# A change to a kernel

A Trainium2 kernel in raw Bass. Each change is traced through the code before it is run; then its result is given, and at the end why.

## The inputs

From the reference program:

~~~python
D_MODEL = 1024
BATCH = 1
SEQ = 256
DEPTH = 2
HEAD_DIM = 64
MIX_WIDTH = D_MODEL
DIFF_WIDTH = MIX_WIDTH // 2
DIFF_HEADS = DIFF_WIDTH // (2 * HEAD_DIM)
SWA_WIDTH = MIX_WIDTH - DIFF_WIDTH
SWA_Q_HEADS = SWA_WIDTH // HEAD_DIM
SWA_KV_HEADS = 2
SWA_GROUP = SWA_Q_HEADS // SWA_KV_HEADS
WINDOW = 128
BLOCK = 128
D_FF = ((8 * D_MODEL // 3 + 127) // 128) * 128
ROPE_THETA = 10000.0
ALPHA = (2.0 * DEPTH) ** 0.25
BETA = (8.0 * DEPTH) ** -0.25
LN_EPS = 1e-5
RMS_EPS = 1e-5
DQ = DIFF_HEADS * 2 * HEAD_DIM
DK = DIFF_HEADS * 2 * HEAD_DIM
DV = DIFF_HEADS * 2 * HEAD_DIM
SQ = SWA_Q_HEADS * HEAD_DIM
SK = SWA_KV_HEADS * HEAD_DIM
SV = SWA_KV_HEADS * HEAD_DIM
IN_COLS = DQ + DK + DV + SQ + SK + SV
CHUNK = 64
D_A = D_MODEL // 2
S5_H = 16
S5_G = D_A // S5_H
S5_P = 64
DT_MIN = 1e-3
DT_MAX = 1e-1
D_B = D_MODEL - D_A
POOL_WINDOWS = (2, 4, 8, 16)
POOL_GROUPS = len(POOL_WINDOWS)
POOL_C = D_B // POOL_GROUPS
SB_HEADS = 16
SB_HEAD_DIM = D_MODEL // SB_HEADS
TOP_K = 2
def setup_inputs(seed=0):
    out = dict(first_inputs(seed))
    for name, value in second_inputs(seed + 1).items():
        if name != "x":
            out[name + "_2"] = value
    return out
def setup_inputs(seed=0):
    import zlib
    import numpy as np
    out = dict(_drawn_inputs(seed))
    spreads = {}
    factors = {'swa_sink': 8.0,
     's5_lambda_re_2': 8.0,
     's5_b_im_2': 2.894,
     's5_c_re_2': 2.69,
     's5_c_im_2': 3.368,
     'ln_ffn_g_2': 3.963}
    for name, (base, spread) in spreads.items():
        noise = np.random.default_rng([zlib.crc32(name.encode()), seed]).standard_normal(out[name].shape)
        drawn = base * np.exp(spread * noise) if base else spread * noise
        out[name] = jnp.asarray(drawn.astype(out[name].dtype))
    for name, factor in factors.items():
        out[name] = (out[name] * factor).astype(out[name].dtype)
    return out
~~~

## The kernel

This version passes the check below. Parts that the changes do not touch are left out, as marked.

~~~python
import math
from contextlib import ExitStack, contextmanager
import numpy as np
import concourse.bass as bass
from concourse import mybir
ALU = mybir.AluOpType
ACT = mybir.ActivationFunctionType
F32 = mybir.dt.float32
F32R = mybir.dt.float32r
I32 = mybir.dt.int32
AX_X = mybir.AxisListType.X
P = 128
T = 256
TT = T // P
D = 1024
KD = D // P
# ... lines 17 to 19 left out
FF_STEPS = D_FF // HALF
# ... lines 21 to 25 left out
HD = 64
# ... lines 27 to 35 left out
FF_PEELED = 3
FF_ROUNDS = (FF_STEPS - 2 - FF_PEELED) // 2
# ... lines 38 to 58 left out
SLOTS = 64
# ... lines 60 to 74 left out
XT_LO_AT = STREAM_AT + 4 * (2 * RAW * UNIT + TT * D + KD * T)
HT_AT = XT_LO_AT + 4 * (KD * T + 2 * TT * HALF)
GATE_AT = XT_LO_AT + 4 * KD * T
X_AT = STREAM_AT + 4 * 2 * RAW * UNIT
C_FREQ, C_TIME, C_PAR, C_END = 0, 32, 96, 98
class Tally:
    def __init__(self, engine):
        self.engine, self.n, self.term = engine, {}, {}
    def __call__(self, sem, k=1):
        self.n[id(sem)] = self.n.get(id(sem), 0) + k
        return self.n[id(sem)] + self.term.get(id(sem), 0)
    def ahead(self, sem, k):
        return self.n.get(id(sem), 0) + k + self.term.get(id(sem), 0)
    @contextmanager
    def loop(self, rounds, per_round):
        start = {id(s): self.n.get(id(s), 0) for s, _ in per_round}
        before = dict(self.n)
        with self.engine.Fori(0, rounds) as i:
            self.term = {id(s): i * k for s, k in per_round}
            yield i
        for s, k in per_round:
            assert self.n.get(id(s), 0) - start[id(s)] == k, (s, k, self.n.get(id(s), 0) - start[id(s)])
            self.n[id(s)] = start[id(s)] + rounds * k
        for key, n in self.n.items():
            assert key in start or n == before.get(key), "a semaphore waited for, but not named"
        self.term = {}
def program(nc, a, out):
    with ExitStack() as ctx:
        def sb(name, shape, dt=F32):
            return ctx.enter_context(nc.sbuf_tensor(name, shape, dt))
        def bank(name):
            return ctx.enter_context(nc.psum_tensor(name, [P, 512], F32))
        def sem(name):
            return ctx.enter_context(nc.semaphore(name))
        extra = sb("extra", [P, 2 * UNIT])
# ... lines 110 to 117 stand in the diff
        ht_lo = sb("ht_lo", [P, 2, T], F32R)
        ln_gb = sb("ln_gb", [P, 2, D])
        ident_first = sb("ident", [P, P])
        stats = sb("stats", [P, TT, 2, 6])
        moments = sb("moments", [P, TT, 2])
        rstd = sb("rstd", [P, TT, 1])
        minus_half = sb("minus_half", [P, 4])
        cst = sb("cst", [P, C_END])
        masks = sb("masks", [P, 2 * TT * HD + TT * T])
        rope = masks[:, 0:2 * TT * HD].rearrange("p (a t d) -> p a t d", a=2, t=TT)
        swa_mask = masks[:, 2 * TT * HD:2 * TT * HD + TT * T].rearrange("p (t c) -> p t c", t=TT)
        causal = sb("causal", [P, P + 1])
        gates = sb("gates", [P, TT, N_EXPERTS])
        small = sb("small", [P, 320])
        params = sb("params", [P, 1064])
        pool_w = sb("pool_w", [P, 4, P])
        rw_hi = sb("rw_hi", [P, KD, N_EXPERTS], F32R)
        rw_lo = sb("rw_lo", [P, KD, N_EXPERTS], F32R)
        before = sb("before", [P, N_EXPERTS, N_EXPERTS])
        half_pi = sb("half_pi", [P, 1])
        position = sb("position", [P, TT], I32)
# ... lines 139 to 147 left out
        overflow = sb("overflow", [P, 1], I32)
        late_far = sb("late_far", [P, P + 2], F32R)
        ident_r = nc.alloc_sbuf_tensor_at("ident_r", [P, P], F32R, offset=IDENT_AT)
        ident = ident_r[:, :].bitcast(F32)
        swa_far = nc.alloc_sbuf_tensor_at("swa_far", [P, TT, T], F32R, offset=MASKS_AT + 8 * TT * HD)
        causal_far = nc.alloc_sbuf_tensor_at("causal_far", [P, P + 2], F32R, offset=CAUSAL_AT)
        y_pair, h_pair = ([ctx.enter_context(nc.psum_tensor(name, [P, TT, 512], F32)) for name in names]
                          for names in (("y0", "y1"), ("hh",)))
# ... lines 156 to 163 stand in the diff
        unit_used = sem("unit_used")
        const_loaded = sem("const_loaded")
        const_made = sem("const_made")
        before_made = sem("before_made")
        ident_made = sem("ident_made")
        masks_ready = sem("masks_ready")
        gb_loaded = sem("gb_loaded")
        x_loaded = [sem(f"x_loaded{t}") for t in range(TT)]
# ... lines 172 to 177 stand in the diff
        ht_lo_ready = sem("ht_lo_ready")
        var_ready = sem("var_ready")
        rstd_ready = sem("rstd_ready")
        x_ready = sem("x_ready")
        x_turned = sem("x_turned")
        xt_hi_ready = sem("xt_hi_ready")
        xt_lo_ready = sem("xt_lo_ready")
        tile_taken = sem("tile_taken")
        dve_link = sem("dve_link")
# ... lines 187 to 202 left out
        pt_ready = sem("pt_ready")
# ... lines 204 to 303 left out
        def _(sp):
            def units(at):
                return a["units"][bass.ds(at, 1)].rearrange("o p c -> (o p) c")
            def load_split(q, row):
                sp.dma_start(raw[q % RAW][:, :], a["units"][row]).then_inc(unit_loaded[q % RAW], 32)
# ... lines 309 to 320 left out
            def load_experts(l):
                q = BEFORE_MOE[l]
                for part in range(2):
                    sp.wait_ge(unit_used, q - 5 + part)
                    for k in (2, 3):
                        load_wide(l, k, (part,))
                for k, free in ((4, q - 2), (5, q - 2), (6, q - 1), (7, q), (8, q)):
                    sp.wait_ge(unit_used, free)
# ... lines 329 to 332 left out
            def load_rounds(first, last):
                with sp.Fori(0, last - first) as i:
                    for s in range(RAW):
                        sp.wait_ge(unit_used, (i + first - 1) * RAW + s + 1)
                        sp.dma_start(raw[s][:, :], units((i + first) * RAW + s)).then_inc(unit_loaded[s], 32)
# ... lines 338 to 341 left out
            for q in range(rounds * RAW, BEFORE_MOE[0]):
# ... lines 343 to 345 left out
                sp.wait_ge(unit_used, q - RAW + 1)
                load_split(q, q)
            load_experts(0)
            for q in range(BEFORE_MOE[0], BEFORE_MOE[1]):
# ... lines 350 to 357 left out
                else:
                    sp.wait_ge(unit_used, q - RAW + 1)
# ... lines 360 to 387 left out
        wt2 = carve(work, 2048, 2, 2, 3 * P)
# ... lines 389 to 393 left out
        after = carve(work, 8192 + 8 * ROW, 2, ROW)
# ... lines 395 to 458 left out
        turned = carve(work, 6144, 4, 2 * SLOTS)
# ... lines 460 to 473 left out
        def _(pool):
# ... lines 475 to 478 left out
            def load(dst, src, to=const_loaded):
                pool.dma_start(dst, src, allow_slow_non_contiguous=True).then_inc(to, 16)
# ... lines 481 to 491 left out
            pool.wait_ge(unit_loaded[2], 32)
# ... lines 493 to 579 left out
        def _(pe):
            seen = Tally(pe)
            n = [0]
            def unit(k):
                s = n[0] % RAW
                n[0] += 1
                pe.wait_ge(lo_ready, seen(lo_ready))
                return [w[s][:, :].rearrange("p (k c) -> p k c", k=k) for w in (hi, lo)]
# ... lines 588 to 601 left out
            def turn_x(t, ready=x_ready):
                if ready is None and t == 1:
                    pe.wait_ge(x_loaded[1], 16)
                for b in range(2):
                    if ready is not None:
                        pe.wait_ge(ready, seen(ready))
                    turn_block(t, b, b, x)
            def turn_pair(r, get):
# ... lines 610 to 616 left out
            def first_tile(banks, half=None, second=lambda: turn_x(1)):
                w = []
                for u in range(2):
                    w.append(unit(4))
                    pe.wait_ge(xt_lo_ready, seen(xt_lo_ready))
                    mm = four(banks[0][:, :], w[u], u, 0, second if u == 1 else None)
                if half is not None:
                    mm.then_inc(half, 1)
                for u in range(2):
                    pe.wait_ge(xt_lo_ready, seen(xt_lo_ready))
                    four(banks[1][:, :], w[u], u, 1).then_inc(unit_used, 1)
            def tile(banks, half=None, middle=None, between=None, late=None):
                for u in range(2):
                    if u == 1 and middle is not None:
                        middle()
                    w = unit(4)
                    for t in range(TT):
                        if u == 0 and t == 1 and between is not None:
                            between()
                        if u == 1 and t == 1 and late is not None:
                            late()
                        mm = four(banks[t][:, :], w, u, t)
# ... lines 639 to 644 stand in the diff
                    for k in range(KD):
                        mm = mm3(pe, banks[t][:, 0:256], xt_part(k, t), (w[0][:, k], w[1][:, k]), k == 0, k == KD - 1)
                mm.then_inc(unit_used, 1)
            def output(halves, cols):
                w = []
                def part(t, at):
                    h_, c = divmod(at, 2)
                    if t == 0:
                        w.append(unit(4))
                    mm = four(y_bank[t][cols[c]][:, :], w[at], halves[h_], t, first=h_ == 0, last=h_ == 1)
                    if t == 1:
                        mm.then_inc(unit_used, 1)
# ... lines 657 to 664 left out
            def turn_h(p=False, tiles=TT):
                if p:
                    pe.wait_ge(p_loaded, seen(p_loaded, 16))
                else:
                    pe.wait_ge(h_ready, seen(h_ready, tiles))
# ... lines 670 to 673 left out
                mm.then_inc(h_turned, 1)
            def turn_half(t, bank_):
                pe.wait_ge(h_ready, seen(h_ready))
                for k in range(2):
                    mm = pe.transpose(bank_[:, k * P:(k + 1) * P], h[:, t, k * P:(k + 1) * P], ident[:, :])
                mm.then_inc(h_turned, 1)
# ... lines 680 to 685 left out
            def down(first, last):
                w = unit(2)
                pe.wait_ge(ht_lo_ready, seen(ht_lo_ready))
                for t in range(TT):
                    for c in range(2):
                        mm = half_down(w, t, c, first, last)
                        if t == 0 and last:
                            mm.then_inc(y_half, 1)
                mm.then_inc(unit_used, 1)
# ... lines 695 to 717 left out
                        mm = pe.transpose(turn_bank[1][:, q * P:(q + 1) * P],
                                          b_w[:, ri, q].rearrange("p k f -> p (k f)"), ident[:, :])
                    mm.then_inc(win_turned, 1)
            def gated(ready, beside=None):
                peeled = FF_PEELED if beside is None else FF_STEPS - 2
                def step(j):
                    if beside is not None:
# ... lines 725 to 730 stand in the diff
                    down(j == 1, False)
                    if beside is not None:
                        beside(j, 2)
                    turn_h()
                first_tile(h_bank, half=first_half, second=lambda: turn_x(1, ready=ready))
# ... lines 736 to 742 stand in the diff
                else:
                    beside(FF_STEPS - 1, 0)
                gate_up = []
                for u in range(2):
                    gate_up.append(unit(4))
                    mm = four(h_bank[0][:, :], gate_up[u], u, 0)
                mm.then_inc(first_half, 1)
                before = unit(2)
                pe.wait_ge(ht_lo_ready, seen(ht_lo_ready))
# ... lines 752 to 755 left out
                final = unit(2)
                pe.wait_ge(ht_lo_ready, seen(ht_lo_ready))
                for c in range(2):
                    half_down(final, 0, c, False, True).then_inc(y_half, 1)
                for u in range(2):
                    four(h_bank[1][:, :], gate_up[u], u, 1).then_inc(unit_used, 1)
                half_down(before, 1, 1, False, False).then_inc(unit_used, 1)
                turn_half(1, h_bank[0])
                if beside is not None:
                    pe.wait_ge(win_copied, 8)
                turn_x(0)
                pe.wait_ge(ht_lo_ready, seen(ht_lo_ready))
                half_down(final, 1, 0, False, True).then_inc(y_half, 1)
                half_down(final, 1, 1, False, True).then_inc(unit_used, 1)
            def hybrid(l):
# ... lines 771 to 789 left out
                def turn(i):
                    if i == 0:
                        pe.wait_ge(col_ready, seen.ahead(col_ready, 2))
# ... lines 793 to 802 left out
                def pv(i):
# ... lines 804 to 806 left out
                    if i < 8 or t == 0:
                        pe.wait_ge(pt_ready, seen(pt_ready))
# ... lines 809 to 812 left out
                    for c in range(1 if i < 8 else 2):
                        if i < 8:
                            cols = slice((i // 2) * P, (i // 2 + 1) * P)
                            dst = y_bank[t][0][:, cols]
                        else:
                            head = 2 * ((i - 8) // 2) + c
                            dst = y_bank[t][0][:, head * HD:(head + 1) * HD]
                            kv = head // (SWA_Q // 2)
                            cols = slice(512 + kv * HD, 512 + (kv + 1) * HD)
# ... lines 822 to 876 left out
            def stick_breaking():
# ... lines 878 to 896 left out
                def turn(p):
# ... lines 898 to 902 left out
                def pv(p):
                    if p == 0:
                        pe.wait_ge(tile_taken, seen(tile_taken, 2 * TT))
                    pe.wait_ge(pt_ready, seen(pt_ready))
# ... lines 907 to 944 left out
            def s5_and_pool():
                first_tile([y_bank[t][0] for t in range(TT)])
                w_u = [unit(4) for _ in range(2)]
                def features(m):
                    if m >= 2:
                        pe.wait_ge(u_ready, m - 1)
                    dst = y_bank[m % 2][1][:, (m // 2) * T:(m // 2 + 1) * T]
                    for u in range(2):
# ... lines 953 to 955 left out
                        if m == 3 and u == 0:
                            mm.then_inc(unit_used, 1)
# ... lines 958 to 970 left out
                def window_means():
                    pe.wait_ge(row_ready, seen(row_ready, TT))
                    pe.wait_ge(pool_loaded, 16 * 2)
                    for g in range(4):
# ... lines 975 to 978 left out
                        if g == 0:
                            mm.then_inc(unit_used, 1)
# ... lines 981 to 991 left out
                def outputs(c):
                    if c >= 2:
                        pe.wait_ge(y_read, c - 1)
                    dst = turn_bank[c % 2]
# ... lines 996 to 1040 left out
                pool_part(1, 0).then_inc(unit_used, 1)
                pool_part(1, 1).then_inc(unit_used, 2)
# ... lines 1043 to 1050 left out
                four(y_bank[1][0][:, :], w[0], 0, 1, first=False, last=True).then_inc(unit_used, 1)
                turn_x(0)
                four(y_bank[1][1][:, :], w[1], 0, 1, first=False, last=True).then_inc(unit_used, 1)
# ... lines 1054 to 1062 left out
            def before_experts(l):
# ... lines 1064 to 1084 left out
                for u in range(2):
                    four(y_bank[1][0][:, :], w[u], u, 1, meanwhile=turn_scores if u == 0 else None).then_inc(unit_used, 1)
# ... lines 1087 to 1089 left out
                mm.then_inc(unit_used, 1)
# ... lines 1091 to 1100 left out
                mm.then_inc(unit_used, 1)
# ... lines 1102 to 1107 left out
                pe.wait_ge(xe_ready[l], seen.ahead(xe_ready[l], 1))
# ... lines 1109 to 1128 left out
            def gathered_experts(l):
# ... lines 1130 to 1182 left out
                def pair(n_):
# ... lines 1184 to 1204 left out
                    if gathering:
                        pe.wait_ge(xe_ready[l], seen.ahead(xe_ready[l], 1))
# ... lines 1207 to 1271 left out
            for l in range(DEPTH):
                gated(None if l == 0 else x_ready)
                hybrid(l)
                gated(x_ready, beside=s5_weights if l == DEPTH - 1 else None)
# ... lines 1276 to 1282 left out
        def _(act):
# ... lines 1284 to 1289 left out
            def split(times=1):
                for _ in range(times):
                    r = n[0] % RAW
                    act.wait_ge(unit_loaded[r], seen(unit_loaded[r], 32))
                    act.activation(hi[r][:, :], raw[r][:, :], ACT.Copy).then_inc(hi_ready, 1)
# ... lines 1295 to 1297 left out
            def stage_done(units):
                seen(unit_used, base[0] + units - seen.n.get(id(unit_used), 0))
                base[0] += units
            def wait_units(k):
                act.wait_ge(unit_used, base[0] + k)
            def gated(aside=(), beside=None):
                def silu(t):
                    act.activation(gate_act[:, t], h_bank[t][:, 0:HALF], ACT.Silu).then_inc(gate_ready, 1)
                def silus():
                    act.wait_ge(first_half, seen(first_half))
                    silu(0)
                    act.wait_ge(unit_used, seen.ahead(unit_used, 2))
                    silu(1)
                def high_h():
# ... lines 1312 to 1326 stand in the diff
                split_to(3)
# ... lines 1328 to 1358 stand in the diff
                wait_units(FF_UNITS - 2)
                silu(1)
# ... lines 1361 to 1366 stand in the diff
                act.activation(xt_hi[:, 4 * b:4 * b + 4, t * P:(t + 1) * P],
                               turn_bank[bank_][:, :].rearrange("p (k t) -> p k t", k=4), ACT.Copy)\
                    .then_inc(xt_hi_ready, 1)
            def high_xt(t):
                for b in range(2):
                    high_block(t, b, b)
            def turned_rows(dsts, scale=1.0):
                for r, dst in enumerate(dsts):
                    act.wait_ge(row_turned, seen(row_turned))
                    act.activation(dst, turn_bank[r % 2][:, :].rearrange("p (m t) -> p m t", m=2), ACT.Copy, scale=scale)\
# ... lines 1377 to 1389 left out
            def hybrid(l):
# ... lines 1391 to 1412 left out
                def copies(i):
                    act.wait_ge(prob_turned, 16 * l + i + 1)
                    n_ = T if i < 8 else 2 * T
                    act.activation(pt1[:, i % 2, 0:n_], turn_bank[i % 2][:, 0:n_], ACT.Copy).then_inc(pt_ready, 1)
# ... lines 1417 to 1433 left out
            def stick_breaking():
# ... lines 1435 to 1438 left out
                def sigmoids(p):
                    b = p % 2
                    act.wait_ge(scores_ready, seen(scores_ready))
                    if p >= 2:
                        act.wait_ge(w_ready, p - 1)
                    act.activation(left[:, b], score[0][:, :, 0:ROW], ACT.Sigmoid, scale=-SCALE).then_inc(left_ready, 1)
                    if p >= 2:
                        act.wait_ge(prob_turned, base + p - 1)
# ... lines 1447 to 1453 stand in the diff
                                   y_bank[b // 2][b % 2][:, :].rearrange("p (k t) -> p k t", k=2), ACT.Copy)\
                        .then_inc(xt_hi_ready, 1)
                for j in range(6):
                    split_to(2 * j + 4)
                    if 1 <= j <= 4:
                        dst = (qt2, kt2)[(j - 1) // 2]
                        k = 4 * ((j - 1) % 2)
                        turned_rows([dst[:, k + 2 * r:k + 2 * r + 2] for r in range(2)])
# ... lines 1462 to 1477 left out
            def s5_parameters():
                act.activation(rw_hi[:, :, :], router_w, ACT.Copy).then_inc(rw_hi_ready, 1)
# ... lines 1480 to 1515 left out
            def s5_and_pool():
# ... lines 1517 to 1519 left out
                for t in range(TT):
                    act.activation(ab_row[t], y_bank[t][0][:, :], ACT.Copy).then_inc(row_ready, 1)
                split_to(7)
                def features(m):
                    act.wait_ge(u_done, m + 1)
                    src = y_bank[m % 2][1][:, (m // 2) * T:(m // 2 + 1) * T].rearrange("p (n j) -> p j n", j=CHUNK)
                    act.activation(u_p[:, m], src, ACT.Copy).then_inc(u_copied, 1)
# ... lines 1527 to 1536 left out
                for b in range(2):
                    act.activation(pooled_t[:, 2 * b:2 * b + 2, :], y_bank[b][0][:, :].rearrange("p (g t) -> p g t", g=2),
                                   ACT.Copy).then_inc(pooled_ready, 1)
# ... lines 1540 to 1552 left out
                def high(c):
                    act.wait_ge(s5_dve, seen(s5_dve))
                    act.activation(xt_hi[:, c, :], y5[:, c], ACT.Copy).then_inc(xt_hi_ready, 1)
# ... lines 1556 to 1582 left out
            def before_experts(l):
# ... lines 1584 to 1588 left out
                act.activation(x_high[:, :, :], x[:, :, :], ACT.Copy).then_inc(x_high_ready, 1)
# ... lines 1590 to 1595 left out
                act.wait_ge(h_turned, seen(h_turned))
                act.activation(ht_hi[:, :, :].rearrange("p k t -> p (k t)"), turn_bank[0][:, :], ACT.Copy)\
                    .then_inc(ht_hi_ready, 1)
# ... lines 1599 to 1620 left out
            def gathered_experts(l):
                def pair(n_):
                    p, next_, gathering = n_ % 2, n_ < PAIRS - 1, n_ < GATHERING
                    act.wait_ge(gate_done[l], seen(gate_done[l]))
                    act.activation(silu, h_bank[0][:, :], ACT.Silu).then_inc(silu_ready[l], 1)
# ... lines 1626 to 1628 left out
                    act.activation(turned.rearrange("p k s -> p (k s)"), h_bank[0][:, :], ACT.Copy).then_inc(turned_ready[l], 1)
                    if gathering:
                        copy_xe(l, n_ // 2 + 1, 2 * p + 1, turn_bank[0])
                    for c, src in enumerate((h_bank[1], turn_bank[1])):
                        act.wait_ge(down_done[l], seen(down_done[l]))
                        act.activation(ye_hi[:, c, :], src[:, :], ACT.Copy).then_inc(ye_high[l], 1)
# ... lines 1635 to 1676 left out
        def _(dve):
# ... lines 1678 to 1683 left out
            def split(times=1):
                for _ in range(times):
                    r = n[0] % RAW
                    dve.wait_ge(hi_ready, seen(hi_ready))
                    dve.tensor_tensor(lo[r][:, :], raw[r][:, :], hi[r][:, :].bitcast(F32), ALU.subtract)\
                        .then_inc(lo_ready, 1)
# ... lines 1690 to 1692 left out
            def wait_units(k):
                dve.wait_ge(unit_used, base[0] + k)
            def low_h():
                dve.wait_ge(ht_hi_ready, seen(ht_hi_ready))
                dve.tensor_tensor(ht_lo[:, :, :].rearrange("p k t -> p (k t)"), turn_bank[0][:, :],
                                  ht_hi[:, :, :].bitcast(F32).rearrange("p k t -> p (k t)"), ALU.subtract)\
                    .then_inc(ht_lo_ready, 1)
            def low_half(t, bank_):
                dve.wait_ge(ht_hi_ready, seen(ht_hi_ready))
                at = (slice(None), slice(None), slice(t * P, (t + 1) * P))
                dve.tensor_tensor(ht_lo[at], bank_[:, 0:2 * P].rearrange("p (k c) -> p k c", k=2), ht_hi[at].bitcast(F32),
                                  ALU.subtract).then_inc(ht_lo_ready, 1)
            def gated(k, aside=(), looped=True):
# ... lines 1706 to 1717 stand in the diff
                split_to(3)
                product(1)
                split_to(4)
# ... lines 1721 to 1736 stand in the diff
                product(0)
                low_half(0, turn_bank[0])
                split_to(FF_UNITS + 2)
                norm_tile(0, k, 2 * ALPHA, 4 * LN_EPS, x_ready, [lambda: dve.wait_ge(y_half, seen(y_half))] * 2)
                product(1)
                low_half(1, h_bank[0])
                low_xt(0)
# ... lines 1744 to 1746 left out
            def matrix_norm(k, units, cols=(0, 1)):
                norm_tile(0, k, ALPHA, LN_EPS, x_ready, [lambda: dve.wait_ge(y_half, seen(y_half))] * 2, cols)
                low_xt(0)
                norm_tile(1, k, ALPHA, LN_EPS, x_ready, [lambda: wait_units(units - 1), lambda: wait_units(units)], cols)
                base[0] += units
            def norm_tile(t, k, coef, eps, done, waits, cols=(0, 1)):
                for n_, c in enumerate(cols):
                    waits[n_]()
                    v = x[:, t, c * 512:(c + 1) * 512]
                    dve.scalar_tensor_tensor(out=v, in0=v, scalar=coef, in1=y_bank[t][c][:, :],
                                             op0=ALU.mult, op1=ALU.add).then_inc(dve_link, 1)
# ... lines 1758 to 1761 left out
                dve.tensor_scalar(moments[:, t, 1:2], moments[:, t, 1:2], eps, None, ALU.add).then_inc(var_ready, 1)
                dve.wait_ge(var_ready, seen(var_ready))
                dve.wait_ge(gb_loaded, 32 * (k + 1))
                link(dve.scalar_tensor_tensor(out=x[:, t, :], in0=x[:, t, :], scalar=moments[:, t, 0:1],
                                              in1=ln_gb[:, 0, :], op0=ALU.subtract, op1=ALU.mult))
                dve.wait_ge(rstd_ready, seen(rstd_ready))
                for c in range(2):
                    v = x[:, t, c * 512:(c + 1) * 512]
                    dve.scalar_tensor_tensor(out=v, in0=v, scalar=rstd[:, t, 0:1], in1=ln_gb[:, 1, c * 512:(c + 1) * 512],
                                             op0=ALU.mult, op1=ALU.add).then_inc(done, 1)
            def low_block(t, b, bank_):
                dve.wait_ge(xt_hi_ready, seen(xt_hi_ready))
                at = (slice(None), slice(4 * b, 4 * b + 4), slice(t * P, (t + 1) * P))
                dve.tensor_tensor(xt_lo[at], turn_bank[bank_][:, :].rearrange("p (k t) -> p k t", k=4),
                                  xt_hi[at].bitcast(F32), ALU.subtract).then_inc(xt_lo_ready, 1)
# ... lines 1777 to 1785 left out
            def make_lambda():
# ... lines 1787 to 1791 left out
                dve.tensor_reduce(lam_e, prod, AX_X, ALU.add).then_inc(lam_sums, 1)
# ... lines 1793 to 1834 left out
            def hybrid(l):
# ... lines 1836 to 1868 left out
                def combine(i):
# ... lines 1870 to 1876 left out
                    dve.scalar_tensor_tensor(out=p1[:, b], in0=e1[:, b, 1], scalar=ratio[:, b], in1=e1[:, b, 0],
                                             op0=ALU.mult, op1=ALU.add).then_inc(prob_ready, 1)
# ... lines 1879 to 1887 left out
                def sum_squares(t):
                    dve.wait_ge(mix_squared, TT * l + t + 1)
                    dve.tensor_reduce(ssq[:, t], heads(rot[:, t]), AX_X, ALU.add).then_inc(squares, 1)
# ... lines 1891 to 1923 left out
                dve.tensor_tensor(sink_e, neg_swa, rows, ALU.add).then_inc(sink_ready, 1)
# ... lines 1925 to 1940 left out
            def stick_breaking():
# ... lines 1942 to 1954 left out
                def low_bank(b):
                    dve.wait_ge(xt_hi_ready, seen(xt_hi_ready))
                    dve.tensor_tensor(xt_lo[:, 2 * b:2 * b + 2, :],
                                      y_bank[b // 2][b % 2][:, :].rearrange("p (k t) -> p k t", k=2),
                                      xt_hi[:, 2 * b:2 * b + 2, :].bitcast(F32), ALU.subtract).then_inc(xt_lo_ready, 1)
# ... lines 1960 to 2004 left out
            def s5_powers():
                def product(dst, left, right, op, n_):
                    dve.tensor_tensor(pow_tmp[:, 0, 0:n_], left[0], left[1], ALU.mult).then_inc(dve_link, 1)
                    dve.tensor_tensor(pow_tmp[:, 1, 0:n_], right[0], right[1], ALU.mult).then_inc(dve_link, 1)
                    dve.wait_ge(dve_link, seen(dve_link, 2))
                    link(dve.tensor_tensor(dst, pow_tmp[:, 0, 0:n_], pow_tmp[:, 1, 0:n_], op))
# ... lines 2011 to 2023 left out
            def s5_angles():
# ... lines 2025 to 2028 left out
                dve.tensor_tensor(trig[:, 0], trig[:, 0], trig[:, 1], ALU.subtract).then_inc(turns_ready, 1)
            def out_weights(k):
# ... lines 2031 to 2038 left out
                for g in range(2):
                    r, cols = slice(P5 * g, P5 * g + P5), slice(H5 * g, H5 * g + H5)
                    dve.tensor_tensor(c_w[r, k, 0, :, cols], c_tmp[r, 0, 0], c_tmp[r, 1, 1], ALU.subtract).then_inc(dve_link, 1)
# ... lines 2042 to 2049 left out
            def in_weights(c):
# ... lines 2051 to 2059 left out
                for g in range(2):
                    r, cols = slice(P5 * g, P5 * g + P5), slice(H5 * g, H5 * g + H5)
                    dve.tensor_tensor(b_w[r, 0, :, :, cols], b_tmp[r, 0], b_tmp[r, 1], ALU.subtract).then_inc(dve_link, 1)
# ... lines 2063 to 2072 left out
            def s5_and_pool():
# ... lines 2074 to 2086 left out
                def gelu(c, part):
                    if part == 0:
                        dve.wait_ge(y_part, c + 1)
                        dve.scalar_tensor_tensor(out=y5[:, c], in0=u_p[:, c].rearrange("p j n -> p (j n)"),
                                                 scalar=d_skip[:, c:c + 1], in1=turn_bank[c % 2][:, 0:T],
                                                 op0=ALU.mult, op1=ALU.add).then_inc(y_read, 1)
                    elif part == 1:
                        dve.wait_ge(s5_act, seen(s5_act))
                        dve.scalar_tensor_tensor(out=g1[c % 2], in0=g1[c % 2], scalar=1.0 / 0.044715, in1=y5[:, c],
                                                 op0=ALU.add, op1=ALU.mult).then_inc(s5_dve, 1)
# ... lines 2097 to 2103 left out
                def scan(c, between=((), (), (), ())):
# ... lines 2105 to 2118 left out
                    dve.tensor_tensor(m5[:, 0, 0], m5[:, 0, 0], m5[:, 1, 1], ALU.add).then_inc(dve_link, 1)
                    dve.tensor_tensor(m5[:, 0, 1], m5[:, 0, 1], m5[:, 1, 0], ALU.subtract).then_inc(dve_link, 1)
# ... lines 2121 to 2133 left out
                    dve.tensor_tensor(s[:, 0], m5[:, 0, 0], m5[:, 1, 1], ALU.subtract).then_inc(dve_link, 1)
                    dve.tensor_tensor(s[:, 1], m5[:, 0, 1], m5[:, 1, 0], ALU.add).then_inc(st_ready, 1)
# ... lines 2136 to 2168 left out
            def before_experts(l):
# ... lines 2170 to 2178 left out
                dve.tensor_tensor(r_sel, turned_s, bias, ALU.add).then_inc(dve_link, 1)
# ... lines 2180 to 2218 left out
                dve.tensor_scalar(slot_of, h_bank[0][:, 0:TT * N_EXPERTS].rearrange("p (t e) -> p t e", t=TT), ELSEWHERE,
                                  None, ALU.add).then_inc(dve_link, 1)
# ... lines 2221 to 2225 left out
                dve.tensor_tensor(x_low[:, :, :], x[:, :, :], x_high.bitcast(F32), ALU.subtract).then_inc(x_low_ready, 1)
# ... lines 2227 to 2250 left out
            def add_half(t, c):
                v = x[:, t, c * 512:(c + 1) * 512]
                dve.tensor_tensor(v, v, y_bank[t][c][:, :], ALU.add).then_inc(dve_link, 1)
# ... lines 2254 to 2256 left out
            def variance(t):
                dve.wait_ge(dve_link, seen(dve_link, 0))
                link(dve.bn_aggr(moments[:, t, :], stats[:, t].rearrange("p c s -> p (c s)")))
                dve.tensor_scalar(moments[:, t, 1:2], moments[:, t, 1:2], LN_EPS, None, ALU.add).then_inc(var_ready, 1)
                dve.wait_ge(var_ready, seen(var_ready))
            def apply_norm(t, done):
# ... lines 2263 to 2265 left out
                for c in range(2):
                    v = x[:, t, c * 512:(c + 1) * 512]
                    dve.scalar_tensor_tensor(out=v, in0=v, scalar=rstd[:, t, 0:1], in1=ln_gb[:, 1, c * 512:(c + 1) * 512],
                                             op0=ALU.mult, op1=ALU.add).then_inc(done, 1)
# ... lines 2270 to 2273 left out
            def mix_parts(l):
                for t in range(TT):
                    dve.scalar_tensor_tensor(out=x[:, t, :], in0=x_low[:, t, :].bitcast(F32), scalar=ALPHA, in1=ple_gate[:, t, :],
                                             op0=ALU.mult, op1=ALU.add).then_inc(x_rebuilt, 1)
                dve.wait_ge(x_rebuilt, TT * (l + 1))
                for t in range(TT):
                    dve.scalar_tensor_tensor(out=x[:, t, :], in0=x_high[:, t, :].bitcast(F32), scalar=ALPHA, in1=x[:, t, :],
                                             op0=ALU.mult, op1=ALU.add).then_inc(x_mixed, 1)
            def mix_input():
                for t in range(TT):
                    dve.scalar_tensor_tensor(out=x[:, t, :], in0=x[:, t, :], scalar=ALPHA, in1=ple_gate[:, t, :],
                                             op0=ALU.mult, op1=ALU.add).then_inc(x_mixed, 1)
# ... lines 2286 to 2491 left out
~~~

## The check

Each version is built for the chip and then run in the instruction-level simulator with its race detector on. The run must end, and the outputs must be finite and agree with the reference within bounds. A version can fail by a data race, a semaphore race, a deadlock, NaN or inf, wrong values, a read of memory that it has not written, or a refusal by the build. The simulator fills memory that was never written with NaN and refuses most reads of bytes that still belong to an earlier tile.

## Change 1, to the kernel above

~~~diff
--- before.py
+++ after.py
@@ -110,8 +110,8 @@
         raw = [sb(f"raw{i}", [P, UNIT]) for i in range(RAW)]
         hi = [sb(f"w_hi{i}", [P, UNIT], F32R) for i in range(RAW)]
         x = sb("x_rows", [P, TT, D])
-        xt_hi = sb("xt_hi", [P, KD, T], F32R)
-        xt_lo = sb("xt_lo", [P, KD, T], F32R)
+        xt_both = sb("xt_both", [P, 2, KD, T], F32R)
+        xt_hi, xt_lo = xt_both[:, 0], xt_both[:, 1]
         gate_h = sb("gate_h", [P, 2, TT, HALF])
         gate_act, h = gate_h[:, 0], gate_h[:, 1]
         ht_hi = sb("ht_hi", [P, 2, T], F32R)
@@ -156,8 +156,8 @@
         y_bank = [[y_pair[c][:, t, :] for c in range(2)] for t in range(TT)]
         h_bank = [h_pair[0][:, t, :] for t in range(TT)]
         score = [h_pair[0], y_pair[1]]
-        turn_pair = ctx.enter_context(nc.psum_tensor("turn", [P, TT, 512], F32))
-        turn_bank = [turn_pair[:, t, :] for t in range(TT)]
+        turn_both = ctx.enter_context(nc.psum_tensor("turn", [P, TT, 512], F32))
+        turn_bank = [turn_both[:, t, :] for t in range(TT)]
         unit_loaded = [sem(f"unit_loaded{i}") for i in range(RAW)]
         hi_ready = sem("hi_ready")
         lo_ready = sem("lo_ready")
@@ -172,6 +172,8 @@
         first_half = sem("first_half")
         y_half = sem("y_half")
         gate_ready = sem("gate_ready")
+        gate_summed = sem("gate_summed")
+        lows_copied = sem("lows_copied")
         h_ready = sem("h_ready")
         h_turned = sem("h_turned")
         ht_hi_ready = sem("ht_hi_ready")
@@ -639,6 +641,19 @@
                         if t == 0 and u == 1 and half is not None:
                             mm.then_inc(half, 1)
                     mm.then_inc(unit_used, 1)
+            def turned_tile(up_free):
+                for u in range(2):
+                    w = unit(4)
+                    for b, dst in enumerate(h_bank + turn_bank):
+                        if u == 0 and b == 2 and up_free:
+                            pe.wait_ge(ht_lo_ready, seen.ahead(ht_lo_ready, 1))
+                        for k in range(4):
+                            cols = slice(b * P, (b + 1) * P)
+                            pe.matmul(dst.rearrange("p (v t) -> p v t", v=2), w[0][:, k, cols], xt_both[:, :, 4 * u + k, :],
+                                      start=u == 0 and k == 0, stop=False)
+                            mm = pe.matmul(dst[:, 0:T], w[1][:, k, cols], xt_hi[:, 4 * u + k, :], start=False,
+                                           stop=u == 1 and k == 3)
+                    mm.then_inc(unit_used, 1)
             def narrow_tile(banks):
                 w = unit(KD)
                 for t in range(TT):
@@ -725,6 +740,11 @@
                         beside(j, 0)
                     if j == 1:
                         pe.wait_ge(h_ready, seen(h_ready))
+                    if j > 1 and beside is None:
+                        turned_tile(j == 2)
+                        down(False, False)
+                        pe.wait_ge(h_ready, seen(h_ready))
+                        return
                     tile(h_bank, half=first_half, between=(lambda: turn_h(tiles=1)) if j == 1 else None)
                     if beside is not None:
                         beside(j, 1)
@@ -736,7 +756,7 @@
                 for j in range(1, peeled + 1):
                     step(j)
                 if beside is None:
-                    with seen.loop(FF_ROUNDS, [(lo_ready, 6), (h_ready, 2 * TT), (ht_lo_ready, 2)]):
+                    with seen.loop(FF_ROUNDS, [(lo_ready, 6), (h_ready, 2), (ht_lo_ready, 2)]):
                         step(FF_PEELED + 1)
                         step(FF_PEELED + 2)
                     n[0] += 6 * (FF_ROUNDS - 1)
@@ -1312,15 +1332,26 @@
                     act.wait_ge(h_turned, seen(h_turned))
                     act.activation(ht_hi[:, :, :].rearrange("p k t -> p (k t)"), turn_bank[0][:, :], ACT.Copy)\
                         .then_inc(ht_hi_ready, 1)
+                def both_silus():
+                    act.wait_ge(unit_used, seen.ahead(unit_used, 2))
+                    act.activation(gate_act[:, :, :], h_pair[0][:, :, T:2 * T], ACT.Copy).then_inc(lows_copied, 1)
+                    act.wait_ge(ht_lo_ready, seen(ht_lo_ready))
+                    act.activation(h[:, :, :], turn_both[:, :, T:2 * T], ACT.Copy).then_inc(lows_copied, 1)
+                    act.wait_ge(gate_summed, seen(gate_summed))
+                    act.activation(gate_act[:, :, :], gate_act[:, :, :], ACT.Silu).then_inc(gate_ready, 1)
+                def high_turned():
+                    act.wait_ge(h_ready, seen(h_ready))
+                    act.wait_ge(unit_used, seen.ahead(unit_used, 3))
+                    act.activation(ht_hi[:, :, :], h[:, :, :], ACT.Copy).then_inc(ht_hi_ready, 1)
                 def high_half(t, bank_):
                     act.wait_ge(h_turned, seen(h_turned))
                     act.activation(ht_hi[:, :, t * P:(t + 1) * P], bank_[:, 0:2 * P].rearrange("p (k c) -> p k c", k=2),
                                    ACT.Copy).then_inc(ht_hi_ready, 1)
                 def step():
                     split()
-                    silus()
+                    both_silus()
                     split()
-                    high_h()
+                    high_turned()
                     split()
                     seen(unit_used, 3)
                 high_xt(1)
@@ -1328,31 +1359,39 @@
                 silus()
                 split_to(4)
                 high_h()
+                seen(h_ready, 2 * TT)
                 seen(unit_used, 2)
                 for j in range(1, (FF_PEELED if beside is None else FF_STEPS - 2) + 1):
                     ahead = peeled_splits(j)
+                    turned = j > 1 and beside is None
+                    if j == 1:
+                        seen(ht_lo_ready)
                     split_to(ahead[0])
                     if beside is not None:
                         beside(j, 0)
-                    silus()
+                    (both_silus if turned else silus)()
                     if beside is not None:
                         beside(j, 1)
                     split_to(ahead[1])
                     if beside is not None:
                         beside(j, 2)
-                    high_h()
+                    (high_turned if turned else high_h)()
+                    if j > 1 and not turned:
+                        seen(h_ready, TT)
                     split_to(ahead[2])
                     seen(unit_used, 3)
                     if j <= len(aside):
                         aside[j - 1]()
                 if beside is None:
-                    with seen.loop(FF_ROUNDS, [(s, 32) for s in unit_loaded] + [(unit_used, 6), (first_half, 2), (h_turned, 2)]):
+                    with seen.loop(FF_ROUNDS, [(s, 32) for s in unit_loaded] + [(unit_used, 6), (gate_summed, 2), (ht_lo_ready, 2), (h_ready, 2)]):
                         step()
                         step()
                     n[0] += 6 * (FF_ROUNDS - 1)
                 else:
                     beside(FF_STEPS - 1, 0)
                 act.wait_ge(first_half, seen(first_half))
+                if beside is None:
+                    act.wait_ge(ht_lo_ready, seen(ht_lo_ready))
                 silu(0)
                 high_half(0, turn_bank[0])
                 split_to(FF_UNITS + 2)
@@ -1361,6 +1400,8 @@
                 high_half(1, h_bank[0])
                 high_xt(0)
                 split_to(FF_UNITS + 3)
+                seen(h_ready, TT)
+                seen(ht_lo_ready, 2 if beside is None else 11)
                 stage_done(FF_UNITS)
             def high_block(t, b, bank_):
                 act.wait_ge(x_turned, seen(x_turned))
@@ -1447,7 +1488,7 @@
                     act.activation(taken[:, b], score[0][:, :, 0:ROW], ACT.Sigmoid, scale=SCALE).then_inc(taken_ready, 1)
                 def copies(p):
                     act.wait_ge(prob_turned, seen(prob_turned))
-                    act.activation(wt2[:, p % 2], turn_pair[:, :, 0:3 * P], ACT.Copy).then_inc(pt_ready, 1)
+                    act.activation(wt2[:, p % 2], turn_both[:, :, 0:3 * P], ACT.Copy).then_inc(pt_ready, 1)
                 def high_bank(b):
                     act.wait_ge(pv_done, base + 2 * b + 2)
                     act.activation(xt_hi[:, 2 * b:2 * b + 2, :],
@@ -1706,12 +1747,22 @@
                 def product(t):
                     dve.wait_ge(gate_ready, seen(gate_ready))
                     dve.tensor_tensor(h[:, t], h_bank[t][:, HALF:2 * HALF], gate_act[:, t], ALU.mult).then_inc(h_ready, 1)
+                def both_products():
+                    dve.wait_ge(lows_copied, seen(lows_copied))
+                    dve.tensor_tensor(gate_act[:, :, :], h_pair[0][:, :, 0:T], gate_act[:, :, :], ALU.add).then_inc(gate_summed, 1)
+                    dve.wait_ge(lows_copied, seen(lows_copied))
+                    dve.tensor_tensor(h[:, :, :], turn_both[:, :, 0:T], h[:, :, :], ALU.add).then_inc(dve_link, 1)
+                    dve.wait_ge(dve_link, seen(dve_link))
+                    dve.wait_ge(gate_ready, seen(gate_ready))
+                    dve.tensor_tensor(h[:, :, :], h[:, :, :], gate_act[:, :, :], ALU.mult).then_inc(h_ready, 1)
+                def low_turned():
+                    dve.wait_ge(ht_hi_ready, seen(ht_hi_ready))
+                    dve.tensor_tensor(ht_lo[:, :, :], h[:, :, :], ht_hi[:, :, :].bitcast(F32), ALU.subtract).then_inc(ht_lo_ready, 1)
                 def step():
                     split()
-                    for t in range(TT):
-                        product(t)
+                    both_products()
                     split()
-                    low_h()
+                    low_turned()
                     split()
                 low_xt(1)
                 product(0)
@@ -1721,16 +1772,20 @@
                 low_h()
                 for j in range(1, (FF_PEELED if looped else FF_STEPS - 2) + 1):
                     ahead = peeled_splits(j)
+                    turned = j > 1 and looped
                     split_to(ahead[0])
-                    for t in range(TT):
-                        product(t)
+                    if turned:
+                        both_products()
+                    else:
+                        for t in range(TT):
+                            product(t)
                     split_to(ahead[1])
-                    low_h()
+                    (low_turned if turned else low_h)()
                     split_to(ahead[2])
                     if j <= len(aside):
                         aside[j - 1]()
                 if looped:
-                    with seen.loop(FF_ROUNDS, [(hi_ready, 6), (gate_ready, 2 * TT), (ht_hi_ready, 2)]):
+                    with seen.loop(FF_ROUNDS, [(hi_ready, 6), (lows_copied, 4), (dve_link, 2), (gate_ready, 2), (ht_hi_ready, 2)]):
                         step()
                         step()
                     n[0] += 6 * (FF_ROUNDS - 1)
~~~

### Trace

1. Hunks in order.
 - `xt_both` [P,2,KD,T] replaces `xt_hi` and `xt_lo`, which become slices of it.
 - `turn_pair` the tensor becomes `turn_both`.
 - New semaphores `gate_summed` and `lows_copied`.
 - PE: `turned_tile` writes the four banks of `h_bank + turn_bank`.
 - PE `gated`: steps j>1 without `beside` use it, then `down`, then one `h_ready` wait; the loop tally for `h_ready` goes from 4 to 2.
 - ACT: `both_silus`, `high_turned`, new tallies on `h_ready` and `ht_lo_ready`, one wait after the loop, end-of-stage adjustments.
 - `copies` in stick-breaking takes the new name.
 - DVE: `both_products`, `low_turned`, new loop tallies.

2. Layout. `sb("xt_both", [P, 2, KD, T], F32R)` has the bytes of the two old buffers, so there is no growth. `xt_both[:, :, 4 * u + k, :]` is [P,2,256]: 512 moving columns into one 2 KiB bank. The Trainium skill's PSUM page allows 512 fp32 per matmul. Legal.

3. Arithmetic of `turned_tile`. Blocks b=0,1 are gate features, b=2,3 up features. The first matmul (u=0,k=0) has `start` and covers all 512 columns; the rest accumulate. Columns 0:T hold hi·hi plus w_lo·x_hi, columns T:2T hold w_hi·x_lo. ACT copies T:2T out and DVE adds 0:T, so the three products are all there. Columns T:2T are not written by any matmul with `stop`; the PSUM page says that `last_mm` has no observable effect on hardware. The result lies as [feature, k, token], the layout of `ht_hi` and `ht_lo`, so no transpose is needed.

4. Do DVE and ACT meet in a PSUM bank? ACT reads `h_pair`, then `turn_both`. DVE's first add waits `lows_copied` 1 and reads `h_pair`, while ACT may read `turn_both`: other banks. DVE's second add waits for the second increment. Each of the two VectorE adds has one PSUM input. Closed by the two increments.

5. Can PE overwrite banks still being read? After `down` PE waits `h_ready`; the final multiply follows `gate_ready` (ACT after `gate_summed`) and `dve_link`, so both adds are finished. At j=2 bank `turn_bank[0]` was last read by `low_h` of step 1. PE has consumed `ht_lo_ready` once in `down` at j=1, so `seen.ahead(ht_lo_ready, 1)` is 2, which is step 1's increment. Good for the first stage.

6. `h_ready` counts. Steps 0 and 1 give 2 each, turned steps 2..9 one each, the final step 2: 14. ACT: `seen(h_ready, 2 * TT)` = 4, then 5, 6, the loop 7..12, then `TT` = 14. PE: 1 and 1 for step 0, 2 for step 1, then singles. All agree. With `beside`: 4 + 8·2 + 2 = 22 on both sides. With D_FF = 2816, FF_STEPS = 11, FF_ROUNDS = 3.

7. `ht_hi` overwritten while in use? `high_turned` waits `unit_used` ahead 3, past the `down` of this step. `ht_lo` follows `ht_hi_ready`. Ordered.

8. `h` overwritten while in use? `low_turned` on DVE reads `h`; in the next step ACT's `act.activation(h[:, :, :], turn_both[:, :, T:2 * T], ACT.Copy)` writes it. The guard is `act.wait_ge(ht_lo_ready, seen(ht_lo_ready))`. In the first stage: ACT has 1 from `if j == 1`, waits 2 at j=2, 3 at j=3 (which is `low_turned` of step 2), the loop 4..9, after it 10, then +2 = 12. DVE increments: 1+9+2 = 12. Exact.

9. Is 12 per stage all that `ht_lo_ready` receives? ACT adds 11+1 for a `beside` stage, also 12. But `low_h` stands at DVE's top level, outside `gated`, while ACT's `high_h` is inside its `gated`. ACT's `before_experts` repeats that body: it waits `h_turned`, copies `turn_bank[0]` into `ht_hi` and increments `ht_hi_ready`. PE's `turn_h(p=True)` waits `p_loaded`. The matching low part on DVE is `low_h`, which increments `ht_lo_ready`. The DVE call is in left-out lines, but the printed partner instructions all fit it. No hunk adds a `seen(ht_lo_ready)` to ACT's `before_experts`, and ACT's old `gated` kept no such tally.

10. Consequence in layer l=1. After layer 0 DVE stands at 12+12+1 = 25 and ACT's tally at 24. First `gated` of l=1: ACT waits 26 at j=2, met by step 0. At j=3 it waits 27, met by step 1's `low_h` (25+2), while the needed `low_turned` of step 2 is 28. Every later trip is one step stale too.

11. Does another chain order `low_turned` of step j before ACT's write in step j+1? ACT first waits `unit_used` for the j+1 tile. PE starts that tile after `h_ready` of j, which precedes `low_turned`. Its units are 3j+2 and 3j+3, needing `lo_ready` count 3j+4. The loop names every `unit_loaded` once (32) for six units, so RAW is 6. Splits stand at 4 after step 0. The tail's `split_to(FF_UNITS + 2)` and `+ 3` are 35 and 36; one split each from 34 fits a count of 3j+7 after step j from step 3 on, reached by twelve splits over the three peeled steps. `peeled_splits` is left out, so this is an inference. At that lead units 3j+2 and 3j+3 are split before `low_turned(j)`, so `lo_ready` gives no order. PE's `down` in j+1 does wait for `ht_lo_ready`, but ACT's copy needs only the tile before it. Nothing orders the two.

12. Effect. The tile takes long, so `low_turned` will usually be finished by then and values stay right; the accesses are still unordered in the happens-before sense.

13. Tail and other counts. `first_half` is no longer raised in turned steps and ACT no longer waits there. DVE's loop tallies (`lows_copied` 4, `dve_link` 2, `gate_ready` 2, `ht_hi_ready` 2) match two trips of `step`. No deadlock is visible: ACT's stale waits are lower, never higher, than the increments that arrive.

14. Weighing. Layout, PSUM banks and most counts close. The weak place is ACT's `ht_lo_ready` tally across `before_experts`, which leaves ACT's write of `h` unordered with DVE's read in layer 1. It depends on a left-out call and on the split lead, both well indicated by printed lines. The forecast is a data race on `h`.

Verdict before the run: it fails with a data race (chance of passing: 37 in 100).

### Result

The version passed the check. It also gave the right result on a Trainium2 chip.

## Why change 1 passed

A near version failed with a data race:

~~~text
RaceCondition: Single-core race (core 0)
WRITE(gate_h) without proper synchronization with prior op READ(gate_h) which is DVE instruction #60, but this WRITE is only synchronized with DVE instructions through #59.
Prior Instruction I-11655 : DVE TensorTensor wait:S[ht_hi_ready]>=4 out=[dt.float32r@ht_lo_set:[[512, 128], [1, 512]]] in=[dt.float32@gate_h_set+512:[[1024, 128], [1, 512]], dt.float32@ht_hi_set:[[512, 128], [1, 512]]] op=AluOpType.subtract  update:S[ht_lo_ready]++1
[cut]
~~~

From that version to this one:

~~~diff
--- before.py
+++ after.py
@@ -1336,4 +1336,5 @@
                     act.wait_ge(unit_used, seen.ahead(unit_used, 2))
                     act.activation(gate_act[:, :, :], h_pair[0][:, :, T:2 * T], ACT.Copy).then_inc(lows_copied, 1)
+                    act.wait_ge(ht_lo_ready, seen(ht_lo_ready))
                     act.activation(h[:, :, :], turn_both[:, :, T:2 * T], ACT.Copy).then_inc(lows_copied, 1)
                     act.wait_ge(gate_summed, seen(gate_summed))
@@ -1364,4 +1365,6 @@
                     ahead = peeled_splits(j)
                     turned = j > 1 and beside is None
+                    if j == 1:
+                        seen(ht_lo_ready)
                     split_to(ahead[0])
                     if beside is not None:
@@ -1381,5 +1384,5 @@
                         aside[j - 1]()
                 if beside is None:
-                    with seen.loop(FF_ROUNDS, [(s, 32) for s in unit_loaded] + [(unit_used, 6), (gate_summed, 2), (h_ready, 2)]):
+                    with seen.loop(FF_ROUNDS, [(s, 32) for s in unit_loaded] + [(unit_used, 6), (gate_summed, 2), (ht_lo_ready, 2), (h_ready, 2)]):
                         step()
                         step()
@@ -1388,4 +1391,6 @@
                     beside(FF_STEPS - 1, 0)
                 act.wait_ge(first_half, seen(first_half))
+                if beside is None:
+                    act.wait_ge(ht_lo_ready, seen(ht_lo_ready))
                 silu(0)
                 high_half(0, turn_bank[0])
@@ -1397,4 +1402,5 @@
                 split_to(FF_UNITS + 3)
                 seen(h_ready, TT)
+                seen(ht_lo_ready, 2 if beside is None else 11)
                 stage_done(FF_UNITS)
             def high_block(t, b, bank_):
~~~

The riskiest place is ACT's `act.activation(h[:, :, :], turn_both[:, :, T:2 * T], ACT.Copy)`: it overwrites `h` while DVE's `low_turned` of the step before may still read it.

The near version lacks `act.wait_ge(ht_lo_ready, seen(ht_lo_ready))` before that write. Its message names DVE #60, a subtract waiting `ht_hi_ready` 4, which is `low_turned` of step 3 in the first stage. The WRITE to `gate_h`, likely this copy in the first loop step, was ordered with DVE only through #59, one instruction short. The earlier `unit_used` wait therefore did not cover the read.

The wait holds only if its number names the right increment. Per looped stage DVE raises `ht_lo_ready` 1 and 1 in steps 0 and 1, 8 in steps 2 to 9, and 2 in the two halves: 12. ACT counts 1 at `if j == 1`, then waits for 2 and 3, then 4 to 9 in the loop, then 10 after it, and adds 2. With `beside` it adds 1 and 11, also 12.

The rule, that a write needs proper synchronization with another engine's read before it, comes from the message. Whether other stages raise `ht_lo_ready` is not printed; the clean run shows no race from a stale wait. The chip run was also right.

The trace in hindsight. Step 10 went wrong: it put the `before_experts` increment ahead of layer 1's `gated` stages, which in the kernel all run before it. Step 9 gave as one ground for a DVE `low_h` call in `before_experts` that `low_h` "stands at DVE's top level, outside `gated`". `low_half` stands at the same level, and its printed calls are inside `gated`, so the placement shows no outside use. ACT's printed copy into `ht_hi` fits such a call but does not prove one.

Step 10's 24, and its waits for 26 and 27, follow from ACT's own tally; its 25 and 28, and the increments that it says meet those waits, rest on the `before_experts` increment coming before layer 1's `gated` stages, so its stale wait was never established. What the printed lines did show was step 8's match of 12 with 12 and the `beside` stage's 1 plus 11; the verdict should have rested on those.

Step 11's view that `lo_ready` gives no order agrees with the near version's message, which stops at #59. That is why the wait is needed, and step 8 had already named it. The layer-1 race the trace forecast did not appear in the run.

To carry over. When a kernel adds a wait on a semaphore that an engine did not count before, total the increments and that engine's tally per stage, including stages that only add to the tally. Do not base a race on an increment without checking that it comes before the waits it is said to make stale.
